# A change to a kernel

A Trainium2 kernel in raw Bass. Each change is traced through the code before it is run; then its result is given, and at the end why.

## The inputs

From the reference program:

~~~python
D_MODEL = 1024
BATCH = 1
SEQ = 256
DEPTH = 2
ATTN_WIDTH = D_MODEL // 2
HEAD_DIM = 64
N_ATTN_HEADS = ATTN_WIDTH // HEAD_DIM
DILATED_PATTERNS = ((128, 1), (512, 4), (2048, 16))
REL_BUCKETS = 32
REL_MAX_DISTANCE = 1024
SSM_WIDTH = D_MODEL - ATTN_WIDTH
SSM_GROUP = 16
SSM_GROUPS = SSM_WIDTH // SSM_GROUP
SSM_STATE = 64
STEP_MIN = 1e-3
STEP_MAX = 1e-1
PEER_HEADS = 8
PEER_KEYS = 128
PEER_EXPERTS = PEER_KEYS * PEER_KEYS
PEER_QUERY_DIM = 128
PEER_TOPK = 16
PEER_CHUNK = 128
EPS = 1e-6
NEG_INF = -1e30
kernel_name = "hybrid_dilated_attn_s5_peer_encoder"
_drawn_inputs = setup_inputs
def setup_inputs(seed: int = 0) -> dict:
    key = jax.random.key(seed)
    ks = jax.random.split(key, 24)
    f32 = jnp.float32
    def nrm(k, shape, scale):
        return jax.random.normal(k, shape, f32) * scale
    mix_in = 3 * ATTN_WIDTH + SSM_WIDTH
    ssm_shape = (DEPTH, 2, SSM_GROUPS, SSM_STATE)
    return {
        "x": nrm(ks[0], (BATCH, SEQ, D_MODEL), 1.0),
        "w_in": nrm(ks[1], (DEPTH, D_MODEL, mix_in), D_MODEL ** -0.5),
        "w_out": nrm(ks[2], (DEPTH, D_MODEL, D_MODEL), D_MODEL ** -0.5),
        "rel_bias": nrm(ks[3], (REL_BUCKETS, N_ATTN_HEADS), 0.5),
        "g_attn": 1.0 + nrm(ks[4], (DEPTH, ATTN_WIDTH), 0.05),
        "g_ssm": 1.0 + nrm(ks[5], (DEPTH, SSM_WIDTH), 0.05),
        "norm_mix": 1.0 + nrm(ks[6], (DEPTH, D_MODEL), 0.05),
        "norm_ffn": 1.0 + nrm(ks[7], (DEPTH, D_MODEL), 0.05),
        "lam_re": -0.5 + nrm(ks[8], ssm_shape, 0.01),
        "lam_im": math.pi * jnp.arange(SSM_STATE, dtype=f32) + nrm(ks[9], ssm_shape, 0.01),
        "log_step": jax.random.uniform(ks[10], (DEPTH, 2, SSM_GROUPS), f32,
                                       minval=math.log(STEP_MIN), maxval=math.log(STEP_MAX)),
        "b_re": nrm(ks[11], (DEPTH, 2, SSM_GROUPS, SSM_STATE, SSM_GROUP), (2 * SSM_GROUP) ** -0.5),
        "b_im": nrm(ks[12], (DEPTH, 2, SSM_GROUPS, SSM_STATE, SSM_GROUP), (2 * SSM_GROUP) ** -0.5),
        "c_re": nrm(ks[13], (DEPTH, 2, SSM_GROUPS, SSM_GROUP, SSM_STATE), (2 * SSM_STATE) ** -0.5),
        "c_im": nrm(ks[14], (DEPTH, 2, SSM_GROUPS, SSM_GROUP, SSM_STATE), (2 * SSM_STATE) ** -0.5),
        "d_skip": nrm(ks[15], (DEPTH, SSM_WIDTH), 1.0),
        "w_glu": nrm(ks[16], (DEPTH, SSM_WIDTH, 2 * SSM_WIDTH), SSM_WIDTH ** -0.5),
        "w_query": nrm(ks[17], (DEPTH, D_MODEL, PEER_HEADS * PEER_QUERY_DIM), D_MODEL ** -0.5),
        "sub_keys": nrm(ks[18], (DEPTH, 2, PEER_HEADS, PEER_KEYS, PEER_QUERY_DIM // 2),
                         (PEER_QUERY_DIM // 2) ** -0.5),
        "expert_u": nrm(ks[19], (DEPTH, PEER_EXPERTS, D_MODEL), D_MODEL ** -0.5),
        "expert_v": nrm(ks[20], (DEPTH, PEER_EXPERTS, D_MODEL), PEER_HEADS ** -0.5),
        "norm_final": 1.0 + nrm(ks[21], (D_MODEL,), 0.05),
    }
def setup_inputs(seed=0):
    import zlib
    import numpy as np
    out = dict(_drawn_inputs(seed))
    spreads = {}
    factors = {}
    for name, (base, spread) in spreads.items():
        noise = np.random.default_rng([zlib.crc32(name.encode()), seed]).standard_normal(out[name].shape)
        drawn = base * np.exp(spread * noise) if base else spread * noise
        out[name] = __import__('jax').numpy.asarray(drawn.astype(out[name].dtype))
    for name, factor in factors.items():
        out[name] = (out[name] * factor).astype(out[name].dtype)
    return out
~~~

## The kernel

This version passes the check below. Parts that the changes do not touch are left out, as marked.

~~~python
import concourse.bass as bass
from concourse import mybir
from contextlib import ExitStack
F32 = mybir.dt.float32
F32R = mybir.dt.float32r
U32 = mybir.dt.uint32
ALU = mybir.AluOpType
ACT = mybir.ActivationFunctionType
AX = mybir.AxisListType
P = 128
D = 1024
S = 256
DEPTH = 2
AW = 512
HD = 64
NH = 8
NQ = 4
DC = D // P
TT = S // P
NT = 8
# ... lines 21 to 25 left out
ROUND = 12582912.0
# ... lines 27 to 34 left out
TOEP = 2 * S
# ... lines 36 to 39 left out
SLOTS = 6
# ... lines 41 to 59 left out
def encoder(nc, x, w_in, w_out, w_glu, w_query, keys, expert_u, expert_v, rel_bias, gains,
            norm_final, ssm_par, ssm_b, ssm_c, consts, bucket_rows, out):
    ctx = ExitStack()
    with ctx:
        def sb(name, shape, dt=F32):
            return ctx.enter_context(nc.sbuf_tensor(name, shape, dt))
        def sem(name):
            return ctx.enter_context(nc.semaphore(name))
        cst = sb("cst", [P, NCONST])
        ident, antiident, iota = cst[:, 0:P], cst[:, P:2 * P], cst[:, 2 * P:3 * P]
        steps_ab = cst[:, 3 * P:3 * P + 32]
        iota16 = cst[:, 2 * P:2 * P + TOPK]
        gain = sb("gain", [P, 28])
        g_mix, g_ffn, g_cat, d_skip = gain[:, 0:8], gain[:, 8:16], gain[:, 16:24], gain[:, 24:28]
        tiny = sb("tiny", [P, 5])
        eps_c, half_pi_c, one_c, quarter_c, half_c = (tiny[:, i:i + 1] for i in range(5))
# ... lines 76 to 99 left out
        arena = sb("arena", [P, PK * S])
        gates = arena[:, :].rearrange("p (c t) -> p c t", t=S)
        at = [0]
        def take(words):
            at[0] += words
            assert at[0] <= PK * S
            return arena[:, at[0] - words:at[0]]
        xs_f = take(TT * D)
        xs = xs_f.rearrange("p (a n) -> p a n", a=TT)
        angle = take(NQ * NT * 32).rearrange("p (n j) -> p n j", j=32)
        par = take(3 * 32).rearrange("p (k n) -> p k n", k=3)
        sm = take(24 * 32).rearrange("p (k n) -> p k n", k=24)
        PAR_READ = -(-at[0] // S)
        c_low_f = take(3 * 2 * NT * 32)
        c_half = [f.rearrange("p (j n m) -> p j n m", j=3, n=2 * NT) for f in (c_low_f, side[:, :])]
        bias_at = at[0]
        bias_f = take(NH * 3 * P)
        bias = bias_f.rearrange("p (h n) -> p h n", h=NH)
# ... lines 118 to 121 left out
        raw_at = at[0]
# ... lines 123 to 126 left out
        attn_f = take(TT * AW)
        attn = attn_f.rearrange("p (a n) -> p a n", a=TT)
        C_RAW = NQ * NT * 2 * 32
        C_TMP = 2 * 2 * NT * 32
# ... lines 131 to 134 left out
        turn_f = take(SLOTS * 2 * S)
        state = turn_f.rearrange("p (s r t) -> p s r t", s=SLOTS, r=2)
        turn2 = take(2 * 2 * S).rearrange("p (s r t) -> p s r t", s=2, r=2)
# ... lines 138 to 144 left out
        w_out_sb = arena[:, big:big + DC * D].rearrange("p (k n) -> p k n", k=DC)
        xn = arena[:, big + DC * D:big + DC * D + TT * D].rearrange("p (a n) -> p a n", a=TT)
        GFIN_READ = -(-(at[0] + D) // S)
# ... lines 148 to 158 stand in the diff
        hT_f = take(DC * S)
        hT = hT_f.rearrange("p (k t) -> p k t", k=DC)
        mixn = hT_f.rearrange("p (a n) -> p a n", a=TT)
        wq_slot = [f.rearrange("p (k n) -> p k n", k=DC) for f in (attn_f, slots)]
        key_slot = v_sb
        at[0] = big
        assert big + DC * D + TT * D >= EARLY * S
# ... lines 166 to 185 left out
        assert at[0] <= stat_end - 32
        xb = xs
        gfin = b_f[:, 0:D]
        rows_sb = sel_T[0:33, 0:2, :].rearrange("p k t -> p (k t)")
# ... lines 190 to 205 stand in the diff
            return sum(n % NT not in DVE_TILES for n in range(m))
        ps = ctx.enter_context(nc.psum_tensor("ps", [P, 8, 512], F32))
        toep_d = nc.dram_tensor("toep_scratch", [NH, TOEP], F32, kind="Internal")
        x_d = nc.dram_tensor("x_scratch", [P, TT * D], F32, kind="Internal")
        s_const = sem("s_const")
        s_memset = sem("s_memset")
        s_xin = sem("s_xin")
        s_rel = sem("s_rel")
        s_relones = sem("s_relones")
        s_toep_mm = sem("s_toep_mm")
        s_toep_sb = sem("s_toep_sb")
        s_toep_d = sem("s_toep_d")
        s_gain = sem("s_gain")
        s_par = sem("s_par")
        s_bias = sem("s_bias")
        s_layer = sem("s_layer")
        s_xsum = sem("s_xsum")
        s_rms = sem("s_rms")
        s_rstd = sem("s_rstd")
        s_xn = sem("s_xn")
        s_tr = sem("s_tr")
        s_hT = sem("s_hT")
# ... lines 228 to 230 left out
        s_coef = sem("s_coef")
        s_w_free = sem("s_w_free")
        s_w_u = sem("s_w_u")
        s_w_qk = sem("s_w_qk")
# ... lines 235 to 240 stand in the diff
        s_v_sb = sem("s_v_sb")
        s_turns = sem("s_turns")
        s_turn_read = sem("s_turn_read")
        s_tab = sem("s_tab")
        s_c = sem("s_c")
# ... lines 246 to 314 left out
        def over(ap, n):
            return ap.unsqueeze(1).broadcast_to([ap.shape[0], n, ap.shape[1]])
        @block.sync
        def _(sp):
            sp.dma_start(par, ssm_par[0:1, :, :, :].rearrange("o p k n -> (o p) k n")).then_inc(s_par, 16)
# ... lines 320 to 325 stand in the diff
            overlap = bass.AP(toep_d, 0, [[1, P], [TOEP, NH], [1, 3 * P]])
            def load_u(l, c, s):
# ... lines 328 to 336 left out
            def load_c(l, at_raw):
                sp.dma_start(arena[:, at_raw:at_raw + C_RAW].rearrange("p (q w) -> p q w", q=NQ),
                             ssm_c[bass.ds(l * NQ, NQ), :, :].rearrange("q p w -> p q w")).then_inc(s_c_ld, 16)
            def load_b(it, half):
                sp.wait_ge(s_bu, NT * it + 4 + 4 * half)
                n = NT * P
                sp.dma_start(b_f[:, half * n:(half + 1) * n],
                             ssm_b[bass.ds(it, 1), :, half * n:(half + 1) * n].rearrange("o p n -> (o p) n"))\
                    .then_inc(s_b_ld[half], 16)
            def first_load(l, part):
                if part == 0:
                    load_w(l * NQ, 3, 1, s_w_u)
                elif part == 1:
                    load_w(l * NQ, 0, 2, s_w_qk)
                elif part == 2:
                    load_w(l * NQ, 2, 1, s_w_v)
# ... lines 353 to 360 stand in the diff
            def layer(l, more):
                sp.wait_ge(s_layer, 1 + l)
                with sp.Fori(0, NQ - 1) as q:
# ... lines 364 to 430 left out
                sp.dma_start(h_raw, hT).then_inc(s_hraw, 16)
# ... lines 432 to 468 left out
                load_c(l + 1 if more else l, raw_at)
                with sp.Fori(0, (WIDE - WIDE_AHEAD - 2) // 2 - 1) as i:
                    late_loads(i + 1)
                for c in range(PK - WIDE_AHEAD, PK):
                    next_v(c, c % 2)
                if not more:
# ... lines 475 to 483 stand in the diff
            for a in range(TT):
                sp.wait_ge(s_fin, a + 1)
                sp.dma_start(out[a * P:(a + 1) * P, :], xn[:, a, :]).then_inc(s_out, 16)
# ... lines 487 to 495 stand in the diff
                for c in range(DC):
                    m = pe.transpose(ps[:, 2 * a + c // 4, (c % 4) * P:(c % 4 + 1) * P],
                                     src[:, a, c * P:(c + 1) * P], ident)
                    if c % 4 == 3:
                        m.then_inc(sem_done, 1)
# ... lines 501 to 509 stand in the diff
                def project(q, kind, lo, hi):
                    it = l * NQ + q
# ... lines 512 to 532 left out
                def b_pair(q, p):
                    it, half = l * NQ + q, p // 2
                    if p % 2 == 0:
                        pe.wait_ge(s_b_ld[half], 16 * (it + 1))
# ... lines 537 to 546 left out
                def c_product(q, n, j, src):
                    k, o = n % 4, n // 4 * S
                    kind, part = ((0, 0), (2, 1), (1, 1), (2, 0))[j]
                    return pe.matmul(ps[32 * k:32 * k + 32, 7, o:o + S], c_of(q, kind, n), src[:, part, :],
                                     start=(j == 0), stop=(j == 3))
                def c_pair(q, p):
                    it = l * NQ + q
                    if p == 0:
                        pe.wait_ge(s_ysum, 1 + it)
                        pe.wait_ge(s_c, 2 * l + q // 2 + 1)
# ... lines 557 to 613 left out
                def attention(q, s, late):
                    if (s, late) == (0, True):
                        if q == 0:
                            pe.wait_ge(s_bias, 16 * (l + 1))
# ... lines 618 to 631 left out
                pe.wait_ge(s_hT, (2 * l + 1) * 4)
# ... lines 633 to 707 left out
                def first_query(a):
                    pe.wait_ge(s_hT, (2 * l + 1) * 4 + 2 * a + 2)
# ... lines 710 to 842 left out
                with pe.Fori(0, (WIDE - WIDE_AHEAD) // 4) as i:
                    for j in range(4):
                        c = i * 4 + j + WIDE_AT
                        down(c, j % 2)
                        pe.wait_ge(s_pre_late, l * WIDE + i * 4 + j + 1)
# ... lines 848 to 853 stand in the diff
            AHEAD_HALF = (0, 1, 0, 1, 0, 1, 0, 1)
            def fenced(func=ACT.Copy):
                act.activation(fence[0:1, 0:1], fence[0:1, 1:2], func)
            def table_of(func):
                act.drain()
                act.activation(fence[0:1, 0:1], fence[0:1, 1:2], func)
            def step_sizes(l):
                act.wait_ge(s_par, 16 * (l + 1))
                act.activation(sm[:, 0, :], par[:, 2, :], ACT.Exp).then_inc(s_p1, 1)
            def step_powers(l):
                act.wait_ge(s_p2, l + 1)
                act.activation(sm[:, 3, :], sm[:, 2, :], ACT.Exp)
                act.activation(sm[:, 9, :], sm[:, 7, :], ACT.Sin, scale=TWO_PI_BELOW)
                act.activation(sm[:, 8, :], sm[:, 7, :], ACT.Abs)
                act.drain()
                act.activation(sm[:, 10, :], sm[:, 8, :], ACT.Sin, scale=-TWO_PI_BELOW, bias=half_pi_c)\
# ... lines 870 to 891 stand in the diff
                    both = tab[:, :, tiles, :].rearrange("p s n t -> p s (n t)")
# ... lines 893 to 898 left out
                    act.activation(both[:, 0, :], ps[:, TURN_BANK, :], ACT.Abs, bias=quarter_c).then_inc(s_turn_read, 1)
# ... lines 900 to 902 left out
                    act.activation(both, both, ACT.Sin, scale=-TWO_PI_BELOW, bias=half_pi_c).then_inc(s_tab, 1)
# ... lines 904 to 910 left out
                def copy_qk(q):
                    act.wait_ge(s_proj, 3 + 3 * (l * NQ + q) + 2)
                    act.activation(qT, ps[:, 1, 0:S], ACT.Copy, scale=HD ** -0.5)
                    act.activation(kT, ps[:, 1, S:2 * S], ACT.Copy).then_inc(s_qk_sb, 1)
# ... lines 915 to 919 left out
                def exps(q, head):
                    act.wait_ge(s_max, (l * NQ + q) * 2 + head + 1)
                    for a in range(TT):
                        s = 2 * head + a
                        m = act.activation(probs[:, s, :], ps[:, SCORE_BANK[head], a * S:(a + 1) * S], ACT.Exp,
                                           bias=stat[:, 8 + s:9 + s], accum_out=stat[:, 12 + s:13 + s])
# ... lines 926 to 930 left out
                def gelu_y(q):
# ... lines 932 to 934 left out
                    act.activation(yT[:, q, :], ysum[:, 1, :], ACT.Gelu).then_inc(s_yT, 1)
                angles(0)
                copy_u(0)
                angles(1)
# ... lines 939 to 945 stand in the diff
                    if more:
# ... lines 947 to 966 left out
                act.activation(stat[:, 20:22], stat[:, 16:18], ACT.Sqrt, bias=eps_c, scale=1.0 / AW)\
                    .then_inc(s_rms, 1)
# ... lines 969 to 978 left out
                act.activation(stat[:, 22:24], stat[:, 18:20], ACT.Sqrt, bias=eps_c, scale=1.0 / AW)\
                    .then_inc(s_rms, 1)
                def high_u(c, s, nth):
                    act.wait_ge(s_u_ld[s], 16 * (l * U_LD[s] + WIDE_LD[s] + nth + 1))
                    act.wait_ge(s_u_mm, 2 + l * PK + c - 1)
                    act.activation(u_hl[s][:, 0, :, :], u_raw[s][:, :, :], ACT.Copy).then_inc(s_u_hi, 1)
                def high_early(c, k, nth, free=True):
# ... lines 986 to 991 left out
                    act.activation(early_hl[k][:, 0, :, :], early_raw[k].rearrange("p (k n) -> p k n", k=DC),
                                   ACT.Copy).then_inc(s_u_hi, 1)
# ... lines 994 to 997 left out
                for a in range(TT):
# ... lines 999 to 1001 left out
                    act.activation(stat[:, 2 + a:3 + a], stat[:, a:a + 1], ACT.Sqrt, bias=eps_c,
                                   scale=1.0 / D).then_inc(s_rms, 1)
                    act.wait_ge(s_hT, (2 * l + 1) * 4 + 2 * a + 2)
                    act.activation(h_hl[:, 0, :, a * P:(a + 1) * P], hT[:, :, a * P:(a + 1) * P], ACT.Copy)\
                        .then_inc(s_hhi, 1)
                def high_v(c, s, raw, signal, nth):
                    act.wait_ge(signal, 16 * nth)
                    act.wait_ge(s_v_mm, 2 + l * PK + c - 1)
                    act.activation(v_hl[s][:, 0, :], raw, ACT.Copy).then_inc(s_v_hi, 1)
# ... lines 1011 to 1023 left out
                def copy_q(h, bank=6):
                    act.wait_ge(s_q, l * PH + h + 1)
                    act.activation(qh, ps[:, bank, 0:S], ACT.Copy).then_inc(s_qh, 1)
# ... lines 1027 to 1055 left out
                act.activation(sel_T[:, 2, :], ps[:, 3, 0:S], ACT.Copy).then_inc(s_selT, 1)
# ... lines 1057 to 1076 left out
                for t in range(N_BATCH):
# ... lines 1078 to 1084 left out
                    act.activation(gates[:, EARLY:PK, t * HOT:(t + 1) * HOT],
                                   ps[:, t % GATE_BANKS, :].rearrange("p (t c) -> p c t", c=PK)[:, EARLY:PK, :],
                                   ACT.Copy).then_inc(s_gates, 1)
# ... lines 1088 to 1115 left out
                with act.Fori(0, (WIDE - WIDE_AHEAD) // 4) as i:
# ... lines 1117 to 1120 left out
                for j in range(WIDE_AHEAD):
                    n = WIDE - WIDE_AHEAD + j
# ... lines 1123 to 1137 stand in the diff
            dve.memset(fence[:, :], 0.0)
            dve.memset(eps_c, EPS)
# ... lines 1140 to 1150 left out
            dve.sem_inc(s_xsum, TT)
# ... lines 1152 to 1157 left out
            def tt(o, a, b, op):
                return dve.tensor_tensor(o, a, b, op)
# ... lines 1160 to 1168 stand in the diff
                tt(sig, lr, step, ALU.mult)
                dve.drain()
                dve.tensor_scalar(turns, theta, INV_TWO_PI, None, ALU.mult)
                dve.drain()
                dve.tensor_scalar(whole, turns, ROUND, ROUND, ALU.add, ALU.subtract)
                dve.drain()
                dve.scalar_tensor_tensor(theta, whole, -TWO_PI_A, theta, ALU.mult, ALU.add)
                dve.drain()
                dve.scalar_tensor_tensor(theta, whole, -TWO_PI_B, theta, ALU.mult, ALU.add)
                dve.drain()
                dve.tensor_scalar(sm[:, 6, :], theta, INV_TWO_PI, None, ALU.mult)
                dve.drain()
# ... lines 1181 to 1243 stand in the diff
                    dve.drain()
                    dve.tensor_scalar(xn[:, a, :], xs[:, a, :], stat[:, 4 + a:5 + a], None, ALU.mult)\
                        .then_inc(s_xn, 1)
                def gained(dst, a, g, transposed, count, done):
                    for j in range(2):
                        dve.wait_ge(transposed, count + 2 * a + j + 1)
# ... lines 1250 to 1260 stand in the diff
                    shape = [P, 2, 16, 16]
                    a_part = some[:, :, 0:16].unsqueeze(3).broadcast_to(shape)
                    if g < FIRST_PAIRS:
                        b_some = some[:, :, 16:32]
                    else:
                        o = n_all + (g - FIRST_PAIRS) * 32
# ... lines 1267 to 1275 left out
                def turn_in(q, n):
# ... lines 1277 to 1285 left out
                    if n in DVE_TILES:
# ... lines 1287 to 1289 left out
                        tt(z[:, 1, :], z[:, 1, :], bu[:, 0, :], ALU.subtract).then_inc(s_pp, 1)
                    else:
# ... lines 1292 to 1294 left out
                        tt(turn2[:, s, :, :], bu, two(0, n), ALU.mult).then_inc(s_pp, 1)
                def scan(q, n):
# ... lines 1297 to 1303 left out
                    for r in range(2):
                        dve.tensor_tensor_scan(z[:, r, :], r_all, z[:, r, :], 0.0,
                                               ALU.mult, ALU.add).then_inc(s_state, 1)
# ... lines 1307 to 1320 left out
                def y_sum(q):
                    it = l * NQ + q
                    dve.wait_ge(s_y, SLOTS + (it + 1) * NT)
                    dve.scalar_tensor_tensor(ysum[:, 0, :], u_all[:, q, 0, :], d_skip[:, q:q + 1], ps[:, 7, 0:S],
                                             ALU.mult, ALU.add)
                    dve.drain()
                    dve.wait_ge(s_yT, 1 + it)
                    tt(ysum[:, 1, :], ysum[:, 0, :], ps[:, 7, S:2 * S][:, ::-1], ALU.add).then_inc(s_ysum, 1)
# ... lines 1329 to 1346 stand in the diff
                        y_sum(q - 1)
                    scan(q, 2 * s)
# ... lines 1349 to 1358 left out
                dve.wait_ge(s_rms, 6 * l + 3)
# ... lines 1360 to 1365 left out
                def mixed(a, j, bank):
                    dve.wait_ge(s_mixtr, 4 * l + 2 * j + a + 1)
                    tt(mixT[:, 4 * j:4 * j + 4, a * P:(a + 1) * P], ps[:, bank, :].rearrange("p (c t) -> p c t", c=4),
                       g_cat[:, 4 * j:4 * j + 4].unsqueeze(2).broadcast_to([P, 4, P]), ALU.mult).then_inc(s_mixT, 1)
# ... lines 1370 to 1372 left out
                def add_x(a, half):
                    dve.wait_ge(s_wo, 4 * l + 2 * a + half + 1)
# ... lines 1375 to 1387 left out
                dve.wait_ge(s_rms, 6 * l + 4)
# ... lines 1389 to 1500 left out
                def weights_early(c, s):
# ... lines 1502 to 1505 left out
                    tt(w_hl[s][:, 1, :], g, w_hl[s][:, 0, :].bitcast(F32), ALU.subtract).then_inc(s_wt, 1)
# ... lines 1507 to 1528 left out
                def pre_wide(n, s, bank):
                    dve.wait_ge(s_wt, l * PK + WIDE_AT + n - 1)
                    dve.wait_ge(s_u_mm, 2 + l * PK + WIDE_AT + n + 1)
                    dve.tensor_reduce(act_w[:, s, :], ps[:, bank, :].rearrange("p (r t) -> p t r", r=2), AX.X, ALU.add)                        .then_inc(s_pre_late, 1)
                for j in range(AHEAD):
# ... lines 1534 to 1536 left out
                        low_u(WIDE_AT + j // 2, j // 2 % 2)
                    if j >= AHEAD - 2:
# ... lines 1539 to 1545 stand in the diff
                    weights(c, j % 2)
                    low_v(c, j % 2, v_raw[j % 2])
                    low_u(c + WIDE_AHEAD, j % 2)
                    pre_wide(i * 4 + j + 2, j % 2, WIDE_BANK[(j + 2) % 4])
                with dve.Fori(0, ANGLES_AT) as i:
# ... lines 1551 to 1562 left out
                dve.wait_ge(s_c, 2 * (l + 2))
                for a in range(TT):
# ... lines 1565 to 1568 left out
                    for half in range(2):
                        o = xs[:, a, half * 512:(half + 1) * 512]
                        m = tt(o, o, ps[:, 2 * a + half, :], ALU.add)
                        if half and a + 1 < TT:
                            m.then_inc(s_xsum, 1)
                m.then_inc(s_xsum, 1)
                dve.wait_ge(s_xsum, (l + 2) * TT)
                dve.memset(fence[:, 2:3], 0.0).then_inc(s_layer, 1)
            dve.wait_ge(s_gfin, 16)
            for a in range(TT):
                dve.wait_ge(s_rms, 6 * DEPTH + a + 1)
                dve.reciprocal(stat[:, 4 + a:5 + a], stat[:, 2 + a:3 + a])
                dve.drain()
                dve.scalar_tensor_tensor(xn[:, a, :], xs[:, a, :], stat[:, 4 + a:5 + a], gfin,
                                         ALU.mult, ALU.mult).then_inc(s_fin, 1)
        @block.gpsimd
        def _(pool):
            def tt(o, a, b, op):
                return pool.tensor_tensor(o, a, b, op)
            def low_early(l, c, k):
# ... lines 1589 to 1618 stand in the diff
                    tt(z[:, 0, :], z[:, 0, :], turn2[:, s, 1, :], ALU.add)
                    tt(z[:, 1, :], z[:, 1, :], turn2[:, s, 0, :], ALU.subtract).then_inc(s_drive, 1)
                def turn_out(q, n):
# ... lines 1622 to 1624 left out
                    tt(outc[n % 4], state[:, (q * NT + n) % SLOTS, :, :], over(tab[:, 1, n, :], 2), ALU.mult)\
# ... lines 1626 to 1632 left out
                pool.wait_ge(s_toep_d, 16)
                for g in range(NQ * PAIRS):
                    q, s = divmod(g, PAIRS)
                    if g + 1 < NQ * PAIRS:
                        for n in range((g + 1) % PAIRS * 2, (g + 1) % PAIRS * 2 + 2):
                            if n not in DVE_TILES:
# ... lines 1639 to 1644 stand in the diff
                for j in range(FREE_AHEAD):
                    low_early(l, EARLY + j, j)
                pool.wait_ge(s_selT, l + 1)
                for t in range(N_BATCH):
                    pool.wait_ge(s_hot1, l * N_BATCH + t + 1)
                    tt(hot1[t % BATCHES], hot1[t % BATCHES], sel_T[:, 2, t * HOT:(t + 1) * HOT].unsqueeze(2)
# ... lines 1651 to 1657 stand in the diff
    import concourse.bacc as bacc
    from concourse.bass_utils import run_bass_kernel_spmd
    f32 = np.float32
    L = DEPTH
    def lay(a, shape, perm, to):
        return np.ascontiguousarray(np.asarray(a).reshape(shape).transpose(perm).reshape(to))
# ... lines 1664 to 1671 left out
    a_v = lay(expert_v, (L, PK, PK, D), (0, 1, 2, 3), (L * PK, PK, D))
    a_gain = np.ascontiguousarray(np.concatenate(
        [columns(norm_mix, 8), columns(norm_ffn, 8), columns(g_attn, 4), columns(g_ssm, 4),
         columns(d_skip, 4)], axis=2))
    def per_state(a):
        return np.asarray(a).reshape(L, 2, NQ, 4, 2, 64).transpose(0, 4, 5, 2, 1, 3).reshape(L, P, 32)
# ... lines 1678 to 1691 stand in the diff
    a_const[:, 0:P] = np.eye(P)
    a_const[:, P:2 * P] = np.eye(P)[::-1]
    a_const[:, 2 * P:3 * P] = np.arange(P)
    a_const[:, 3 * P:3 * P + 16] = 16 * np.arange(16)
    a_const[:, 3 * P + 16:] = np.arange(16)
    delta = np.arange(TOEP) - (S - 1)
# ... lines 1698 to 1719 left out
~~~

## The check

Each version is built for the chip and then run in the instruction-level simulator with its race detector on. The run must end, and the outputs must be finite and agree with the reference within bounds. A version can fail by a data race, a semaphore race, a deadlock, NaN or inf, wrong values, a read of memory that it has not written, or a refusal by the build. The simulator fills memory that was never written with NaN and refuses most reads of bytes that still belong to an earlier tile. The race detector takes semaphore waits and drains, with what follows from them, as order. Queue order serves between TensorE's matmuls and transposes, except in the row-tile case below; on another engine it does not order a compute instruction's write after an earlier compute instruction's read, whatever the distance. It also counts as data races, when nothing orders them, two engines on one PSUM bank and 32-partition quadrant, reads included; two matmuls from different row tiles of one tiling mode into one bank and quadrant; and two Pool instructions in which different Q7 cores both read or both write the same 16 partitions, the cores being counted from each operand's start partition. A wait on an engine's compute instruction covers its earlier compute instructions. Most reads of SBUF or PSUM bytes last written under another tensor's name are refused, padding included.

## Change 1, to the kernel above

~~~diff
--- before.py
+++ after.py
@@ -148,11 +148,12 @@
         b_f = take(NT * 2 * P)
         b_sb = b_f.rearrange("p (n r m) -> p n r m", n=NT, r=2)
         mixT = b_f.rearrange("p (k t) -> p k t", k=DC)
-        first_c = at[0]
         probs_f = take(4 * S)
+        c_raw_first = probs_f.rearrange("p (q r n m) -> p q r n m", q=2, r=2, n=NT)
         probs = probs_f.rearrange("p (s t) -> p s t", s=4)
         pT = take(2 * S).rearrange("p (s a t) -> p s a t", s=2, a=TT)
-        yT = take(4 * S).rearrange("p (k t) -> p k t", k=4)
+        yT_f = take(4 * S)
+        yT = yT_f.rearrange("p (k t) -> p k t", k=4)
         ysum = take(2 * S).rearrange("p (s t) -> p s t", s=2)
         stat = take(32)
         stat_end = at[0]
@@ -190,16 +191,16 @@
         rel_sb = sel_T[0:33, 2, 0:NH]
         toep_sb = act_w[0:NH, :, :].rearrange("p k t -> p (k t)")
         def c_raw_at(o):
-            return arena[:, o:o + C_RAW].rearrange("p (n r m) -> p n r m", n=NQ * NT, r=2)
+            return arena[:, o:o + C_RAW].rearrange("p (q r n m) -> p q r n m", q=NQ, r=2, n=NT)
         def c_tmp_at(o):
-            return arena[:, o:o + C_TMP].rearrange("p (j n m) -> p j n m", j=2, n=2 * NT)
+            return arena[:, o:o + C_TMP]
         def c_of(q, kind, n):
             return c_half[q // 2][:, kind, q % 2 * NT + n, :]
         SCORE_BANK = (2, 4)
         MAG_BANK = 3
         WIDE_BANK = (6, 7, 4, 5)
         TURN_BANK = 0
-        FIRST_PAIRS = 3
+        FIRST_PAIRS = 4
         DVE_TILES = (1, 3, 5)
         POOL_TILES = NQ * (NT - len(DVE_TILES))
         def pool_drives(m):
@@ -235,6 +236,7 @@
         s_w_v = sem("s_w_v")
         s_b_ld = [sem(f"s_b_ld{i}") for i in range(2)]
         s_c_ld = sem("s_c_ld")
+        s_c_late = sem("s_c_late")
         s_proj = sem("s_proj")
         s_u_sb = sem("s_u_sb")
         s_qk_sb = sem("s_qk_sb")
@@ -320,6 +322,7 @@
             sp.dma_start(cst[:, :], consts).then_inc(s_const, 16)
             for a in range(TT):
                 sp.dma_start(xs[:, a, :], x[a * P:(a + 1) * P, :]).then_inc(s_xin, 16)
+            sp.dma_start(gain[:, :], gains[0:1, :, :].rearrange("o p n -> (o p) n")).then_inc(s_gain, 16)
             sp.wait_ge(s_relones, 1)
             sp.dma_start(rel_sb[0:32, :], rel_bias).then_inc(s_rel, 16)
             sp.dma_start(rows_sb, bucket_rows).then_inc(s_rel, 16)
@@ -353,8 +356,10 @@
                 else:
                     sp.dma_start(gain[:, :], gains[bass.ds(l, 1), :, :].rearrange("o p n -> (o p) n"))\
                         .then_inc(s_gain, 16)
-                    sp.wait_ge(s_toep_d, 16)
-                    sp.dma_start(bias, overlap).then_inc(s_bias, 16)
+                    load_bias()
+            def load_bias():
+                sp.wait_ge(s_toep_d, 16)
+                sp.dma_start(bias, overlap).then_inc(s_bias, 16)
             def load_par(l):
                 sp.dma_start(par, ssm_par[bass.ds(l, 1), :, :, :].rearrange("o p k n -> (o p) k n"))\
                     .then_inc(s_par, 16)
@@ -475,9 +480,16 @@
                     sp.wait_ge(s_wt, l * PK + GFIN_READ)
                     sp.dma_start(gfin, norm_final.partition_broadcast(P)).then_inc(s_gfin, 16)
             first_load(0, 0)
-            load_c(0, first_c)
-            for part in range(1, 4):
-                first_load(0, part)
+            sp.dma_start(c_raw_first.rearrange("p q r n m -> p q (r n m)"),
+                         ssm_c[0:2, :, :].rearrange("q p w -> p q w")).then_inc(s_c_ld, 16)
+            first_load(0, 1)
+            first_load(0, 2)
+            sp.wait_ge(s_toep_mm, 1)
+            for q in range(2, NQ):
+                sp.dma_start(c_half[1][:, 0:2, (q - 2) * NT:(q - 1) * NT, :].rearrange("p r n m -> p r (n m)"),
+                             ssm_c[q:q + 1, :, :].rearrange("o p w -> (o p) w").rearrange("p (r w) -> p r w", r=2))\
+                    .then_inc(s_c_late, 16)
+            load_bias()
             with sp.Fori(0, DEPTH - 1) as l:
                 layer(l, True)
             layer(DEPTH - 1, False)
@@ -487,9 +499,6 @@
             sp.wait_ge(s_out, 16 * TT)
         @block.tensor
         def _(pe):
-            pe.wait_ge(s_const, 16)
-            pe.wait_ge(s_rel, 32)
-            pe.matmul(ps[0:NH, 0, :], rel_sb, rows_sb, start=True, stop=True).then_inc(s_toep_mm, 1)
             AHEAD_BANK = (6, 6, 7, 7, 4, 4, 5, 5)
             AHEAD_HALF = (0, 1, 0, 1, 0, 1, 0, 1)
             def transposes(src, a, sem_done):
@@ -501,9 +510,11 @@
             def keep_busy(n, bank):
                 for _ in range(n):
                     pe.matmul(ps[:, bank, 0:S], ident, cst[:, 0:S], start=True, stop=True)
+            pe.wait_ge(s_const, 16)
+            keep_busy(8, 7)
+            pe.wait_ge(s_rel, 32)
+            pe.matmul(ps[0:NH, 4, :], rel_sb, rows_sb, start=True, stop=True).then_inc(s_toep_mm, 1)
             with pe.Fori(0, DEPTH) as l:
-                pe.wait_ge(s_toep_sb, 1)
-                keep_busy(10, 7)
                 for a in range(TT):
                     pe.wait_ge(s_xn, 4 * l + a + 1)
                     transposes(xn, a, s_tr)
@@ -848,6 +859,7 @@
                         up_wide(c + WIDE_AHEAD, early_hl[j % 2], AHEAD_BANK[2 * j])
                 for c in range(PK - WIDE_AHEAD, PK):
                     down(c, c % 2, last=(c == PK - 1))
+                keep_busy(10, 7)
         @block.scalar
         def _(act):
             AHEAD_BANK = (6, 6, 7, 7, 4, 4, 5, 5)
@@ -870,22 +882,26 @@
                     .then_inc(s_p3, 1)
             act.wait_ge(s_memset, 1)
             step_sizes(0)
+            def squares(src, n, j, scratch):
+                return act.activation(scratch[:, 0:n], src, ACT.Square, accum_out=stat[:, j:j + 1])
+            def row_norm(a):
+                if a:
+                    act.drain()
+                squares(xs[:, a, :], D, a, turn_f)
+                act.drain()
+                act.activation(stat[:, 2 + a:3 + a], stat[:, a:a + 1], ACT.Sqrt, bias=eps_c,
+                               scale=1.0 / D).then_inc(s_rms, 1)
+            table_of(ACT.Sqrt)
+            for a in range(TT):
+                act.wait_ge(s_xin, 16 * (a + 1))
+                row_norm(a)
+            act.drain()
             step_powers(0)
             act.wait_ge(s_toep_mm, 1)
-            act.activation(toep_sb, ps[0:NH, 0, :], ACT.Copy).then_inc(s_toep_sb, 1)
+            act.activation(toep_sb, ps[0:NH, 4, :], ACT.Copy).then_inc(s_toep_sb, 1)
             act.wait_ge(s_toep_sb, 1)
             act.dma_start(toep_d.ap(), toep_sb).then_inc(s_toep_d, 16)
-            def squares(src, n, j, scratch):
-                return act.activation(scratch[:, 0:n], src, ACT.Square, accum_out=stat[:, j:j + 1])
             with act.Fori(0, DEPTH) as l:
-                table_of(ACT.Sqrt)
-                for a in range(TT):
-                    act.wait_ge(s_xsum, l * TT + a + 1)
-                    act.wait_ge(s_xin, 16 * (a + 1))
-                    squares(xs[:, a, :], D, a, turn_f)
-                    act.drain()
-                    act.activation(stat[:, 2 + a:3 + a], stat[:, a:a + 1], ACT.Sqrt, bias=eps_c,
-                                   scale=1.0 / D).then_inc(s_rms, 1)
                 table_of(ACT.Sin)
                 def angles(g):
                     tiles = slice(g % PAIRS * 2, g % PAIRS * 2 + 2)
@@ -939,7 +955,7 @@
                 angles(2)
                 copy_qk(0)
                 copy_v(0)
-                act.wait_ge(s_c, 2 * (l + 1))
+                act.wait_ge(s_c, 2 * l + 1)
                 for q in range(NQ):
                     more = q + 1 < NQ
                     angles(q * PAIRS + 3)
@@ -1123,15 +1139,10 @@
                     late_v(WIDE_AT + n, j % 2, AHEAD // 2 + n // 2)
                     if j < 2:
                         gelu_wide(n + 2, j % 2)
-            table_of(ACT.Sqrt)
-            for a in range(TT):
-                act.wait_ge(s_xsum, DEPTH * TT + a + 1)
-                if a:
-                    act.drain()
-                squares(xs[:, a, :], D, a, turn_f)
-                act.drain()
-                act.activation(stat[:, 2 + a:3 + a], stat[:, a:a + 1], ACT.Sqrt, bias=eps_c,
-                               scale=1.0 / D).then_inc(s_rms, 1)
+                table_of(ACT.Sqrt)
+                for a in range(TT):
+                    act.wait_ge(s_xsum, (l + 1) * TT + a + 1)
+                    row_norm(a)
         @block.vector
         def _(dve):
             dve.memset(rel_sb, 1.0).then_inc(s_relones, 1)
@@ -1160,9 +1171,6 @@
             lr, li, step = par[:, 0, :], par[:, 1, :], sm[:, 0, :]
             theta, sig, mag, turns, whole, phi = (sm[:, i, :] for i in (1, 2, 3, 4, 5, 7))
             n_all = NQ * NT
-            def wide(i):
-                return sm[:, i, :].unsqueeze(2).broadcast_to([P, n_all, 32])
-            ab = over(steps_ab, n_all)
             def step_angles(l):
                 dve.wait_ge(s_p1, l + 1)
                 tt(theta, li, step, ALU.mult)
@@ -1181,63 +1189,67 @@
                 dve.tensor_scalar(sm[:, 6, :], sm[:, 6, :], 0.5, -0.5, ALU.min, ALU.max)
                 dve.drain()
                 dve.tensor_copy(phi, sm[:, 6, :]).then_inc(s_p2, 1)
-            part_turns = turn2[:, :, :, :].rearrange("p s r t -> p (s r t)").rearrange("p (n j) -> p n j", j=32)
-            def fine_angles(part):
+            turns_f = turn2[:, :, :, :].rearrange("p s r t -> p (s r t)").rearrange("p (n j) -> p n j", j=32)
+            every, first, others = slice(0, n_all), slice(0, NT), slice(NT, n_all)
+            def fine_angles(part, tiles=every):
+                n = tiles.stop - tiles.start
+                some, part_turns, ab = angle[:, tiles, :], turns_f[:, tiles, :], over(steps_ab, n)
+                def wide(i):
+                    return sm[:, i, tiles].unsqueeze(2).broadcast_to([P, n, 32])
                 dve.drain()
                 if part == 0:
                     dve.tensor_scalar(sm[:, 11, :], sm[:, 6, :], GRID14, GRID14, ALU.add, ALU.subtract)
                     dve.drain()
                     tt(sm[:, 12, :], sm[:, 6, :], sm[:, 11, :], ALU.subtract)
                 if part == 1:
-                    tt(angle, wide(11), ab, ALU.mult)
+                    tt(some, wide(11), ab, ALU.mult)
                 if part in (2, 6):
-                    dve.tensor_scalar(part_turns, angle, ROUND, ROUND, ALU.add, ALU.subtract)
+                    dve.tensor_scalar(part_turns, some, ROUND, ROUND, ALU.add, ALU.subtract)
                 if part in (3, 7):
-                    tt(angle, angle, part_turns, ALU.subtract)
+                    tt(some, some, part_turns, ALU.subtract)
                 if part == 4:
                     tt(part_turns, wide(12), ab, ALU.mult)
                 if part == 5:
-                    tt(angle, angle, part_turns, ALU.add)
+                    tt(some, some, part_turns, ALU.add)
             sin, cos = sm[:, 9, :], sm[:, 10, :]
-            re, im, den, tmp = (sm[:, i, :] for i in (13, 14, 15, 16))
-            f_re, f_im, nf_re, nf_im = (sm[:, i, :] for i in (17, 18, 19, 20))
+            re, im, den, tmp, re_by, im_by = (sm[:, i, :] for i in (13, 14, 15, 16, 21, 22))
+            f_re, f_im, nf_re, nf_im, cross = (sm[:, i, :] for i in (17, 18, 19, 20, 23))
+            def divisors(l):
+                dve.wait_ge(s_par, 16 * (l + 1))
+                tt(den, lr, lr, ALU.mult)
+                tt(tmp, li, li, ALU.mult)
+                dve.drain()
+                tt(den, den, tmp, ALU.add)
+                dve.drain()
+                dve.reciprocal(den, den)
+                dve.drain()
+                tt(re_by, lr, den, ALU.mult)
+                tt(im_by, li, den, ALU.mult)
             def coefficients(l, part):
+                dve.drain()
                 if part == 0:
-                    dve.drain()
                     dve.wait_ge(s_p3, l + 1)
                     tt(re, mag, cos, ALU.mult)
                     tt(im, mag, sin, ALU.mult)
-                    tt(den, lr, lr, ALU.mult)
-                    tt(tmp, li, li, ALU.mult)
                     dve.drain()
                     dve.tensor_scalar(re, re, -1.0, None, ALU.add)
-                    tt(den, den, tmp, ALU.add)
                 if part == 1:
-                    dve.drain()
-                    dve.reciprocal(den, den)
-                    tt(f_re, re, lr, ALU.mult)
-                    tt(tmp, im, li, ALU.mult)
+                    tt(f_re, re, re_by, ALU.mult)
+                    tt(tmp, im, im_by, ALU.mult)
+                    tt(cross, im, re_by, ALU.mult)
+                    tt(den, re, im_by, ALU.mult)
                     dve.drain()
                     tt(f_re, f_re, tmp, ALU.add)
-                    tt(f_im, im, lr, ALU.mult)
-                    dve.drain()
-                    tt(tmp, re, li, ALU.mult)
-                if part == 2:
-                    dve.drain()
-                    tt(f_im, f_im, tmp, ALU.subtract)
-                    tt(f_re, f_re, den, ALU.mult)
-                    dve.drain()
-                    tt(f_im, f_im, den, ALU.mult)
-                    dve.tensor_scalar(nf_re, f_re, -1.0, None, ALU.mult)
-                    dve.drain()
-                    dve.tensor_scalar(nf_im, f_im, -1.0, None, ALU.mult).then_inc(s_coef, 1)
+                    tt(f_im, cross, den, ALU.subtract)
+                    tt(nf_im, den, cross, ALU.subtract)
+                    dve.drain()
+                    dve.tensor_scalar(nf_re, f_re, -1.0, None, ALU.mult).then_inc(s_coef, 1)
+            divisors(0)
             dve.wait_ge(s_const, 16)
             step_angles(0)
-            for part in range(8):
-                fine_angles(part)
-            for part in range(3):
-                coefficients(0, part)
-            with dve.Fori(0, DEPTH) as l:
+            fine_angles(0)
+            fine_angles(1, first)
+            for l in range(DEPTH):
                 def normed(a, count):
                     dve.wait_ge(s_rms, count)
                     dve.reciprocal(stat[:, 4 + a:5 + a], stat[:, 2 + a:3 + a])
@@ -1250,11 +1262,19 @@
                         tt(dst[:, 4 * j:4 * j + 4, a * P:(a + 1) * P],
                            ps[:, 2 * a + j, :].rearrange("p (c t) -> p c t", c=4),
                            g[:, 4 * j:4 * j + 4].unsqueeze(2).broadcast_to([P, 4, P]), ALU.mult).then_inc(done, 1)
-                for a in range(TT):
-                    normed(a, 6 * l + a + 1)
+                def first_angles(parts, tiles):
+                    if l == 0:
+                        for part in parts:
+                            fine_angles(part, tiles)
+                normed(0, 6 * l + 1)
+                first_angles((2,), first)
+                normed(1, 6 * l + 2)
+                first_angles((3, 4), first)
                 dve.wait_ge(s_gain, 16 * (l + 1))
-                for a in range(TT):
-                    gained(hT, a, g_mix, s_tr, 8 * l, s_hT)
+                gained(hT, 0, g_mix, s_tr, 8 * l, s_hT)
+                first_angles((5,), first)
+                gained(hT, 1, g_mix, s_tr, 8 * l, s_hT)
+                first_angles((6, 7), first)
                 def block_turns(g):
                     q, p = divmod(g, PAIRS)
                     some = angle[:, q * NT + 2 * p:q * NT + 2 * p + 2, :]
@@ -1329,18 +1349,26 @@
                 dve.wait_ge(s_tr, 8 * l + 4)
                 dve.memset(fence[:, 2:3], 0.0)
                 block_turns(0)
+                if l == 0:
+                    coefficients(0, 0)
+                    coefficients(0, 1)
                 block_turns(1)
                 dve.wait_ge(s_p3, l + 1)
                 dve.tensor_copy(ps[:, MAG_BANK, 0:n_all], mag)
+                first_angles((1,), others)
                 turn_in(0, 0)
                 turn_in(0, 1)
                 block_turns(2)
+                first_angles((2, 3), others)
                 for g in range(NQ * PAIRS):
                     q, s = divmod(g, PAIRS)
                     if g + 1 < NQ * PAIRS:
                         for j in range(2):
                             turn_in((g + 1) // PAIRS, (g + 1) % PAIRS * 2 + j)
                     if g == 0:
+                        first_angles((4, 5, 6, 7), others)
+                    if g == 1:
+                        dve.drain()
                         dve.tensor_copy(ps[:, MAG_BANK, n_all:n_all + (NQ * NT - 2 * FIRST_PAIRS) * 16]
                                         .rearrange("p (n b) -> p n b", b=16), angle[:, 2 * FIRST_PAIRS:, 16:32])
                     if q and s == 1:
@@ -1539,7 +1567,9 @@
                         pre_wide(j - AHEAD + 2, j % 2, WIDE_BANK[j - AHEAD + 2])
                     if j == 1:
                         step_angles(l + 1)
-                    if j in (5, 6, 7):
+                    if j == 3:
+                        divisors(l + 1)
+                    if j in (5, 6):
                         coefficients(l + 1, j - 5)
                 def late_block(i, j):
                     c = i * 4 + j + WIDE_AT
@@ -1589,30 +1619,40 @@
                 pool.wait_ge(s_u_hi, l * SPLIT + c + 1)
                 tt(early_hl[k][:, 1, :, :], early_raw[k].rearrange("p (k n) -> p k n", k=DC),
                    early_hl[k][:, 0, :, :].bitcast(F32), ALU.subtract).then_inc(s_u_lo, 1)
-            def c_terms(l, raw, tmp):
+            def c_ready(l):
                 pool.wait_ge(s_coef, l + 1)
                 pool.wait_ge(s_c_ld, 16 * (l + 1))
                 tt(fence[:, 3:4], fence[:, 4:5], fence[:, 4:5], ALU.add)
-                for half in range(2):
-                    tiles = slice(half * 2 * NT, (half + 1) * 2 * NT)
-                    def f(i):
-                        return sm[:, i, tiles].unsqueeze(2).broadcast_to([P, 2 * NT, 32])
-                    cre, cim, c = raw[:, tiles, 0, :], raw[:, tiles, 1, :], c_half[half]
-                    pool.drain()
-                    tt(tmp[:, 0, :, :], cre, f(17), ALU.mult)
-                    tt(tmp[:, 1, :, :], cim, f(18), ALU.mult)
-                    pool.drain()
-                    tt(c[:, 0, :, :], tmp[:, 0, :, :], tmp[:, 1, :, :], ALU.subtract)
-                    tt(c[:, 1, :, :], tmp[:, 1, :, :], tmp[:, 0, :, :], ALU.subtract)
-                    pool.drain()
-                    tt(tmp[:, 0, :, :], cre, f(20), ALU.mult)
-                    tt(tmp[:, 1, :, :], cim, f(19), ALU.mult)
-                    pool.drain()
-                    tt(c[:, 2, :, :], tmp[:, 0, :, :], tmp[:, 1, :, :], ALU.add).then_inc(s_c, 1)
+            def c_terms(q, nq, part, cre, cim, words):
+                n = nq * NT
+                tmp = words[:, 0:2 * n * 32].rearrange("p (j q n m) -> p j q n m", j=2, q=nq, n=NT)
+                c = c_half[q // 2][:, :, q % 2 * NT:q % 2 * NT + n, :].rearrange("p j (q n) m -> p j q n m", q=nq)
+                def f(i):
+                    return sm[:, i, q * NT:q * NT + n].rearrange("p (q n) -> p q n", q=nq).unsqueeze(3)\
+                        .broadcast_to([P, nq, NT, 32])
+                pool.drain()
+                if part == 0:
+                    tt(tmp[:, 0, :, :, :], cre, f(20), ALU.mult)
+                    tt(tmp[:, 1, :, :, :], cim, f(19), ALU.mult)
+                if part == 1:
+                    tt(c[:, 2, :, :, :], tmp[:, 0, :, :, :], tmp[:, 1, :, :, :], ALU.add)
+                if part == 2:
+                    tt(tmp[:, 0, :, :, :], cre, f(17), ALU.mult)
+                    tt(tmp[:, 1, :, :, :], cim, f(18), ALU.mult)
+                if part == 3:
+                    tt(c[:, 0, :, :, :], tmp[:, 0, :, :, :], tmp[:, 1, :, :, :], ALU.subtract)
+                    m = tt(c[:, 1, :, :, :], tmp[:, 1, :, :, :], tmp[:, 0, :, :, :], ALU.subtract)
+                    if q + nq in (2, NQ):
+                        m.then_inc(s_c, 1)
+            def c_terms_late(q, part):
+                raw = c_half[1][:, :, (q - 2) * NT:(q - 1) * NT, :].rearrange("p j (q n) m -> p j q n m", q=1)
+                c_terms(q, 1, part, raw[:, 0, :, :, :], raw[:, 1, :, :, :], yT_f[:, 2 * S:4 * S])
             pool.wait_ge(s_memset, 1)
             pool.wait_ge(s_toep_mm, 1)
-            c_terms(0, c_raw_at(first_c), c_tmp_at(first_c + C_RAW))
-            with pool.Fori(0, DEPTH) as l:
+            c_ready(0)
+            for part in range(4):
+                c_terms(0, 2, part, c_raw_first[:, :, 0, :, :], c_raw_first[:, :, 1, :, :], yT_f)
+            for l in range(DEPTH):
                 def drives(q, n):
                     s, it, z = n % 2, l * NQ + q, state[:, (q * NT + n) % SLOTS, :, :]
                     pool.wait_ge(s_pp, 2 + it * NT + n + 1)
@@ -1639,6 +1679,10 @@
                                 drives((g + 1) // PAIRS, n)
                     for j in range(2):
                         turn_out(q, 2 * s + j)
+                    if l == 0 and g == 0:
+                        pool.wait_ge(s_c_late, 32)
+                    if l == 0 and g < 8:
+                        c_terms_late(2 + g // 4, g % 4)
                 with pool.Fori(0, EARLY_LD) as i:
                     for k in range(4):
                         low_early(l, i * 4 + k, k)
@@ -1651,7 +1695,11 @@
                        .broadcast_to([P, HOT, PK]), ALU.mult).then_inc(s_gated, 1)
                 pool.drain()
                 pool.wait_ge(s_wt, l * PK + TMP_READ)
-                c_terms(l + 1, c_raw_at(raw_at), c_tmp_at(raw_at + 4 * S + TT * P + TT * AW))
+                c_ready(l + 1)
+                raw, words = c_raw_at(raw_at), c_tmp_at(raw_at + 4 * S + TT * P + TT * AW)
+                for q in range(0, NQ, 2):
+                    for part in range(4):
+                        c_terms(q, 2, part, raw[:, q:q + 2, 0, :, :], raw[:, q:q + 2, 1, :, :], words)
 def kernel(x, w_in, w_out, rel_bias, g_attn, g_ssm, norm_mix, norm_ffn, lam_re, lam_im, log_step,
            b_re, b_im, c_re, c_im, d_skip, w_glu, w_query, sub_keys, expert_u, expert_v, norm_final):
     import numpy as np
@@ -1678,14 +1726,14 @@
     steps = np.broadcast_to(np.asarray(log_step)[..., None], (L, 2, 32, 64))
     a_par = np.ascontiguousarray(np.stack([per_state(lam_re), per_state(lam_im), per_state(steps)], axis=2))
     a_b = np.zeros((L, NQ, 4, 2, 16, 2, 4, 2, 2, 64), f32)
-    a_c = np.zeros((L, NQ, 2, 64, 2, 4, 2, 2, 16), f32)
+    a_c = np.zeros((L, NQ, 2, 64, 2, 2, 4, 2, 16), f32)
     for r, (b, c) in enumerate(((b_re, c_re), (b_im, c_im))):
         b = np.asarray(b).reshape(L, 2, NQ, 4, 2, 64, 16)
         c = np.asarray(c).reshape(L, 2, NQ, 4, 2, 16, 64)
         for k in range(4):
             for g in range(2):
                 a_b[:, :, k, g, :, :, k, r, g, :] = b[:, :, :, k, g].transpose(0, 2, 4, 1, 3)
-                a_c[:, :, g, :, :, k, r, g, :] = c[:, :, :, k, g].transpose(0, 2, 4, 1, 3)
+                a_c[:, :, g, :, r, :, k, g, :] = c[:, :, :, k, g].transpose(0, 2, 4, 1, 3)
     a_b = a_b.reshape(L * NQ, P, NT * 2 * P)
     a_c = a_c.reshape(L * NQ, P, NT * 2 * 32)
     a_const = np.zeros((P, NCONST), f32)
~~~

### Trace

1. Hunks in order.
- Arena: `c_raw_first` names `probs_f`, `yT_f` names yT's words.
- C layout becomes (q r n m). `FIRST_PAIRS` goes 3 to 4. `s_c_late` is new.
- SP: gain is loaded early, c for q 0-1 goes to probs, c for q 2-3 goes to `c_half[1]`, and `load_bias` is split out.
- PE: the Toeplitz product moves to bank 4, the `s_toep_sb` wait goes, and `keep_busy` moves.
- ACT: `row_norm` runs before the loop and at each layer's end; the wait on `s_c` is `2 * l + 1`.
- DVE: `fine_angles` takes a tile range, `divisors` is new, `coefficients` has two parts, and `first_angles` is interleaved with layer 0.
- Pool: `c_terms` is in parts, with late parts inside the g loop.
- Host: `a_c` axes are permuted.

2. Do the C sizes fit? `c_raw_first` has 2·2·8·32 = 1024 words and `probs_f` has 4·256 = 1024. The first tmp is 2·16·32 = 1024, equal to `yT_f`. The late tmp is 2·8·32 = 512, equal to `yT_f[:, 2 * S:4 * S]`. The host writes (r, n-direction, k, g, 16), and the kernel reads r first, then n as direction and k, then m as 32. These agree.

3. Is `s_c` counted right? `if q + nq in (2, NQ)` signals for (0,2), giving 1. Late q=2 gives 3 and no signal; late q=3 gives 4 and a signal. Later layers signal at 2 and 4. That is two per layer, matching `2 * l + q // 2 + 1` on PE and `2 * (l + 2)` on DVE. ACT's exps write probs only after `2 * l + 1`, which follows part 3 of the first half, so the raw C in probs has been consumed.

4. Can the in-place late C lose its raw data? Parts 0 and 2 read j=0,1; part 1 writes j=2; part 3 overwrites j=0,1. Every part opens with `pool.drain()`, so these are ordered. The late tmp lies in yT rows 2 and 3, and gelu for q=2 follows PE's c_pair(2), which waits for `s_c` 2. `s_c_late` reaches 32 from two DMAs and the full sum is awaited, so both have landed.

5. Do the `s_rms` counts hold? Two increments come before the loop. Each layer then gives 1+1 (mix), 2 (ffn) and 2 (end), which is six. `normed(0, 6 * l + 1)` and the final `6 * DEPTH + a + 1` match. The end norms wait for `(l + 1) * TT + a + 1`, and the initial `sem_inc(s_xsum, TT)` supplies the offset.

6. Does bank 4 collide? ACT reads `ps[0:NH, 4, :]` after `s_toep_mm`, while PE no longer waits for `s_toep_sb`. The transposes at the loop's start use banks 0-3 and the opening `keep_busy` uses 7. Head-1 scores use bank 4 but need q and k from ACT's `copy_qk`, which is later in ACT's queue than the copy. The projection banks for u and v are left out, so this cannot be fully closed. The early `keep_busy(8, 7)` needs only `cst`, covered by `s_const`.

7. Does the MAG bank fit with `FIRST_PAIRS = 4`? n_all = 32, and the copy covers (32-8)·16 = 384 columns, ending at 416 of 512. `angle[:, 8:, 16:32]` has 24 tiles. Pairs 0-3 read tiles 0-7 from SBUF, which is the `first` range. The copy moves to g == 1 behind a drain, after part 7 of `others`. The amounts agree.

8. What scratch do the split angles use? `turns_f = turn2[:, :, :, :].rearrange("p s r t -> p (s r t)")` is cut into 32-word tiles. `first` takes words 0-255 and `others`, slice(8, 32), takes words 256-1023. In turn2, (s=0, r=0) is words 0-255, (s=0, r=1) is 256-511, and s=1 is 512-1023. So `others` covers the r=1 half of slot 0 and all of slot 1.

9. Is turn2 idle while `others` is processed? Layer 0, DVE order: `first_angles((1,), others)` writes only angle. `turn_in(0, 0)` has n=0, not in DVE_TILES (1, 3, 5), so it takes `tt(turn2[:, s, :, :], bu, two(0, n), ALU.mult).then_inc(s_pp, 1)`. Pool's `drives` has `s = n % 2`, and its tile-0 call reads `turn2[:, s, 1, :]` (words 256-511) after waiting for `s_pp` 3. Then come `turn_in(0, 1)`, `block_turns(2)` and `first_angles((2, 3), others)`. Part 2 writes `part_turns`, words 256-1023, with only `dve.drain()` before it. A DVE drain says nothing about a Pool read.

10. Could a left-out wait supply the order? Bodies of turn_in and block_turns are partly hidden, so the g=0 trip is a second test. DVE runs turn_in(0, 2) and turn_in(0, 3), then `first_angles((4, 5, 6, 7), others)`. Tile 2 is a Pool tile with s=0, so it puts its product in words 0-511. Part 4 then runs `tt(part_turns, wide(12), ab, ALU.mult)` over 256-1023. Part 6 writes them again. Only turn_in(0, 3) lies between. Its natural waits are for its own bu and for a slot already used, not for Pool's consumption of tile 2. The scan, which needs `s_drive`, comes later in the trip. No printed line orders DVE's write after Pool's read.

11. Does timing hide it? Pool first does four parts of `c_terms` after `s_coef`, then drives, so it tends to be late. Its addition can then take scratch values in place of the bu products. The race detector needs no bad timing: it takes semaphores and drains as order, and DVE and Pool are separate engines. The passing version ran all eight parts for layer 0 before the layer loop, so their scratch use ended before the first turn_in.

12. Remaining places. `divisors(l + 1)` at j == 3 writes sm 15, 16, 21 and 22, and `coefficients` begins with a drain. In part 1, `den` is rewritten from re and im_by, with a drain before its readers. `s_coef` rises once per layer on the last op. No deadlock appears: SP's `s_toep_d` wait rests on ACT, which rests on xin, par and DVE's step angles, all issued earlier.

13. Weighing: counts and shapes agree throughout. The fault met first is the turn2 overlap in layer 0, DVE's part 2 write of words 256-511 against Pool's read for tile 0, repeated by parts 4 and 6 against tile 2. Wrong values could follow, but the unordered pair should be reported first. The forecast is a data race, with the hidden turn_in waits as the main doubt.

Verdict before the run: it fails with a data race (chance of passing: 9 in 100).

### Result

The version failed with a semaphore race.

~~~text
SemaphoreRace: Activation (I-4099) waits for semaphore $102 s_xin >= 16, which can be met by SP (I-54) (incremented it to 16) and also by SP (I-55) (incremented it to 32): on hardware the wait may pass after either.
~~~

## Trying a fix

SP issues two loads that each add 16 to `s_xin`: I-54 brings it to 16, I-55 to 32. ACT's I-4099, `act.wait_ge(s_xin, 16 * (a + 1))` with a = 0, counts one. I-55 is ordered neither after that wait nor after I-54's completion, so shares of both may supply the 16. The change moved the wait out of the layer loop and dropped the `s_xsum` wait before it. ACT must count all 32; a left-out wait may count the shared semaphore too, so its numbering stays. Trace steps 8 to 10 give a second unordered pair: the `others` scratch in `turn2` against Pool's reads. State slots 4 and 5 are unused until `turn_in(0, 4)`, given a drain after the last angle part.

~~~diff
--- before.py
+++ after.py
@@ -893,6 +893,6 @@
                                scale=1.0 / D).then_inc(s_rms, 1)
             table_of(ACT.Sqrt)
+            act.wait_ge(s_xin, 16 * TT)
             for a in range(TT):
-                act.wait_ge(s_xin, 16 * (a + 1))
                 row_norm(a)
             act.drain()
@@ -1191,8 +1191,10 @@
                 dve.tensor_copy(phi, sm[:, 6, :]).then_inc(s_p2, 1)
             turns_f = turn2[:, :, :, :].rearrange("p s r t -> p (s r t)").rearrange("p (n j) -> p n j", j=32)
+            late_turns = turn_f[:, 4 * 2 * S:6 * 2 * S].rearrange("p (n j) -> p n j", j=32)
             every, first, others = slice(0, n_all), slice(0, NT), slice(NT, n_all)
             def fine_angles(part, tiles=every):
                 n = tiles.stop - tiles.start
-                some, part_turns, ab = angle[:, tiles, :], turns_f[:, tiles, :], over(steps_ab, n)
+                words = late_turns if tiles is others else turns_f
+                some, part_turns, ab = angle[:, tiles, :], words[:, tiles, :], over(steps_ab, n)
                 def wide(i):
                     return sm[:, i, tiles].unsqueeze(2).broadcast_to([P, n, 32])
@@ -1267,4 +1269,5 @@
                         for part in parts:
                             fine_angles(part, tiles)
+                        dve.drain()
                 normed(0, 6 * l + 1)
                 first_angles((2,), first)
~~~

A count of 32 needs both loads whole, so no other increment can meet ACT's wait. The `others` scratch takes words 256 to 1023 of the 1024 in state slots 4 and 5, which Pool does not read before `turn_in` fills them; the drain orders that later write. Neither edit adds a wait on Pool, so no deadlock is expected. The doubts are left-out overlays of `turn_f` and the left-out projection banks beside the Toeplitz result in bank 4. Chance of passing: 62 in 100.

The patched version passed the check.

The pass confirms that a wait for both `s_xin` loads removes the reported race; the patched version was not run on a chip. The patch cures the fault, but the norm of x block 0 no longer overlaps the load of block 1. The scratch move and the drain, which stands after all seven `first_angles` calls of layer 0, were not tested alone. That state slots 4 and 5 are unused until `turn_in(0, 4)` rests partly on left-out lines.

## Why change 1 failed

The deciding rule is in the message and in the Trainium skill's page on DMA: two DMAs in flight that share a semaphore can satisfy the first one's wait before its data has landed. On a chip, `squares(xs[:, a, :], D, a, turn_f)` for a = 0 may then read stale words.

The sharing and both waits also stood in the passing kernel. There ACT came to them after `s_toep_mm`, `s_toep_sb` and `s_xsum`. Whether the left-out lines before `dve.sem_inc(s_xsum, TT)` or the `s_rel` loads behind the Toeplitz product supplied the order is not shown; either is inferred.

The trace in hindsight. No step examined the moved `act.wait_ge(s_xin, 16 * (a + 1))`. Step 5 visited the same hoisted block but counted only `s_rms` and `s_xsum`. Step 12 used xin only to exclude deadlock. Step 4 had applied the full-sum rule to `s_c_late` (32 from two DMAs); applied to `s_xin`, where 16 is awaited out of 32, it would have shown the fault.

The turn2 overlap of steps 8 to 10 is a separate suspicion that the runs neither confirm nor refute. The printed code supports it, but the patched version moved that scratch to state slots in the same try, so no run showed the overlap with the `s_xin` fault gone. Step 13 ranked it as the fault met first, although the `s_xin` wait comes earlier in the program. The verdict therefore named a data race where the run reported a semaphore race.

To carry over. When a change moves a wait on a DMA semaphore to an earlier place, or drops a wait that stood before it, list every DMA that may be in flight on that semaphore. Where several may be in flight together, a wait for less than their full sum does not identify which load has landed.
